# A change to a kernel

A Trainium2 kernel in raw Bass. Each change is traced through the code before it is run; then its result is given, and at the end why.

## The inputs

From the reference program:

~~~python
D_MODEL = 1024
BATCH = 1
SEQ = 128
DEPTH = 2
DEC_BATCH = 1
DEC_SEQ = 512
PAST_LEN = 128
GRID_W = 64
HEAD_DIM = 64
N_Q_HEADS = 8
N_KV_HEADS = 2
Q_PER_KV = N_Q_HEADS // N_KV_HEADS
ATTN_WIDTH = N_Q_HEADS * HEAD_DIM
KV_WIDTH = N_KV_HEADS * HEAD_DIM
WINDOW = 128
BLOCK = 128
ROPE_BASE = 10000.0
ROT_AXIS = HEAD_DIM // 2
SG_GROUPS = 8
SG_CHUNK = 128
SG_WIDTH = D_MODEL - ATTN_WIDTH
SG_GROUP_DIM = SG_WIDTH // SG_GROUPS
IN_WIDTH = ATTN_WIDTH + 2 * KV_WIDTH + 2 * SG_WIDTH
SPLITS = (ATTN_WIDTH, ATTN_WIDTH + KV_WIDTH, ATTN_WIDTH + 2 * KV_WIDTH,
          ATTN_WIDTH + 2 * KV_WIDTH + SG_WIDTH)
PEER_HEADS = 8
PEER_KEYS = 128
PEER_EXPERTS = PEER_KEYS * PEER_KEYS
PEER_QDIM = 256
PEER_HALF = PEER_QDIM // 2
PEER_TOPK = 16
TOKEN_BLOCK = 128
LN_EPS = 1e-5
NEG_INF = -1e30
DEEPNORM_ALPHA = (2.0 * DEPTH) ** 0.25
DEEPNORM_BETA = (8.0 * DEPTH) ** -0.25
kernel_name = 'hymba_gmlp_swa_peer_deepnorm_step'
_drawn_inputs = setup_inputs
def setup_inputs(seed: int = 0) -> dict:
    key = jax.random.key(seed)
    ks = jax.random.split(key, 32)
    f32 = jnp.float32
    nrm = lambda k, shape, s: (jax.random.normal(k, shape, f32) * s)
    D = D_MODEL
    return {
        'x_prompt': nrm(ks[0], (BATCH, SEQ, D), 1.0),
        'x_sample': nrm(ks[1], (DEC_BATCH, DEC_SEQ, D), 1.0),
        'cache_k': nrm(ks[2], (DEC_BATCH, DEPTH, PAST_LEN, N_KV_HEADS, HEAD_DIM), 1.0),
        'cache_v': nrm(ks[3], (DEC_BATCH, DEPTH, PAST_LEN, N_KV_HEADS, HEAD_DIM), 1.0),
        'c': nrm(ks[4], (DEC_BATCH, D), 1.0),
        'c_ctx': nrm(ks[5], (D,), 1.0),
        'w_mod': nrm(ks[6], (DEPTH, D, 6 * D), D ** -0.5),
        'b_mod': nrm(ks[7], (DEPTH, 6 * D), 0.02),
        'w_in': nrm(ks[8], (DEPTH, D, IN_WIDTH), D ** -0.5),
        'sg_ln_g': 1.0 + nrm(ks[9], (DEPTH, SG_WIDTH), 0.02),
        'sg_ln_b': nrm(ks[10], (DEPTH, SG_WIDTH), 0.02),
        'w_s': nrm(ks[11], (DEPTH, SG_GROUPS, SG_CHUNK, SG_CHUNK), SG_CHUNK ** -0.5),
        'b_s': nrm(ks[12], (DEPTH, SG_GROUPS, SG_CHUNK), 0.02),
        'attn_sink': nrm(ks[13], (DEPTH, N_Q_HEADS), 0.1),
        'w_o': nrm(ks[14], (DEPTH, D, D), D ** -0.5 * DEEPNORM_BETA),
        'ln1_g': 1.0 + nrm(ks[15], (DEPTH, D), 0.02),
        'ln1_b': nrm(ks[16], (DEPTH, D), 0.02),
        'peer_wq': nrm(ks[17], (DEPTH, D, PEER_HEADS * PEER_QDIM), D ** -0.5),
        'peer_k1': nrm(ks[18], (DEPTH, PEER_KEYS, PEER_HALF), PEER_HALF ** -0.5),
        'peer_k2': nrm(ks[19], (DEPTH, PEER_KEYS, PEER_HALF), PEER_HALF ** -0.5),
        'peer_u': nrm(ks[20], (DEPTH, PEER_EXPERTS, D), D ** -0.5),
        'peer_v': nrm(ks[21], (DEPTH, PEER_EXPERTS, D), DEEPNORM_BETA),
        'ln2_g': 1.0 + nrm(ks[22], (DEPTH, D), 0.02),
        'ln2_b': nrm(ks[23], (DEPTH, D), 0.02),
    }
def setup_inputs(seed=0):
    import zlib
    import numpy as np
    out = dict(_drawn_inputs(seed))
    spreads = {}
    factors = {'sg_ln_g': 4.285, 'sg_ln_b': 4.36, 'b_s': 4.445, 'attn_sink': 55.798}
    for name, (base, spread) in spreads.items():
        noise = np.random.default_rng([zlib.crc32(name.encode()), seed]).standard_normal(out[name].shape)
        drawn = base * np.exp(spread * noise) if base else spread * noise
        out[name] = __import__('jax').numpy.asarray(drawn.astype(out[name].dtype))
    for name, factor in factors.items():
        out[name] = (out[name] * factor).astype(out[name].dtype)
    return out
~~~

## The kernel

This version passes the check below. Parts that the changes do not touch are left out, as marked.

~~~python
from contextlib import ExitStack
import concourse.bass as bass
from concourse import mybir
F32 = mybir.dt.float32
U32 = mybir.dt.uint32
ALU = mybir.AluOpType
ACT = mybir.ActivationFunctionType
AX = mybir.AxisListType
P = 128
D = 1024
DC = D // P
DEPTH = 2
TILES = 5
GROUPS = {"P": [0], "S": [1, 2, 3, 4]}
HEADS = 8
HD = 64
KV = 2
AW = HEADS * HD
SGG = 8
EXPERTS = 128 * 128
TOPK = 16
PH = 8
SLOTS = PH * TOPK
ALPHA = (2.0 * DEPTH) ** 0.25
EPS = 1e-5
NEG = -8e30
LOWEST = -3.4e38
WR = 5
MR = 6
GR = 8
COLS = 512
IN_COLS = [(0, 512), (512, 256), (768, 512), (1280, 512)]
T_ROWS = 2 * SLOTS
L_ROWS = TILES * T_ROWS
ITERS = SLOTS // GR
def blocks(t):
    return ([t - 1] if t > 0 else []) + [t, 4] + ([t + 1] if t < 3 else [])
def mask_cols(group, t):
    if group == "P":
        return P, 2 * P
    return (0 if t > 0 else P), (4 * P if t < 3 else 3 * P)
def plan_jobs():
    jobs = []
    for g, tiles in GROUPS.items():
        nt = len(tiles)
        jobs += [(("xT", g, c), f"T{c % 2}") for c in range(DC)]
        for n in range(4):
            jobs += [(("in", g, n, t), f"P{t if g == 'S' else n}") for t in range(nt)]
        if g == "S":
            jobs.append((("cT", g), "T1"))
        jobs.append((("kT", g), "T0"))
        for t in range(nt):
            jobs.append((("qT", g, t), "T1"))
            for h in range(HEADS + 1):
                if h < HEADS:
                    jobs.append((("score", g, t, h), "T0"))
                if h:
                    jobs.append((("pT", g, t, h - 1), "T1"))
            jobs.append((("attn", g, t), "O"))
            jobs.append((("gate", g, t), "O"))
            jobs += [(("yT", g, t, half), f"T{half}") for half in range(2)]
        for n in range(2):
            jobs += [(("out", g, n, t), f"P{t if g == 'S' else n}") for t in range(nt)]
        jobs += [(("hT", g, c), f"T{c % 2}") for c in range(DC)]
        for n in range(4):
            for j in range(4):
                jobs.append((("query", g, 4 * n + j), f"P{j}"))
            for j in range(4):
                jobs.append((("keys", g, 4 * n + j), f"T{j % 2}"))
    return jobs
BANK, NTH, TOTAL = {}, {}, {}
for _job, _bank in plan_jobs():
    TOTAL[_bank] = TOTAL.get(_bank, 0) + 1
    BANK[_job], NTH[_job] = _bank, TOTAL[_bank]
MOD_USES = DEPTH * 6
def full_at(job, l):
    return (MOD_USES if BANK[job][0] == "P" else 0) + l * TOTAL[BANK[job]] + NTH[job]
def emptied_at(job, l):
    return full_at(job, l) + 1
def x_at(l, tiles):
    return l * TILES + (tiles + 1)
def build(nc, x_prompt, x_sample, cache_k, cache_v, cond, w_mod, b_col, b_mod, w_in, sg_ln_g, sg_ln_b,
          w_sT, b_sT, attn_sink, w_o, ln1_g, ln1_b, peer_wq, keysT, peer_u, peer_v, ln2_g, ln2_b, consts,
          y_prompt, y_sample, state_k, state_v):
    mod_rows = nc.dram_tensor("mod_rows", (DEPTH, 2, 4, D), F32, kind="Internal").ap()
    tables = (peer_u.rearrange("l e d -> (l e) d"), peer_v.rearrange("l e d -> (l e) d"))
    def chunks(w):
        return w.rearrange("l (c p) n -> l p c n", p=P)
    with ExitStack() as ctx:
        def sb(name, shape, dt=F32):
            return ctx.enter_context(nc.sbuf_tensor(name, shape, dt))
        def sem(name):
            return ctx.enter_context(nc.semaphore(name))
        x = sb("x", [P, TILES, D])
        h2 = sb("h2", [P, TILES, D])
        area = sb("area", [P, 6 * D])
# ... lines 97 to 101 left out
        m_slots = area[:, :].rearrange("p (s c n) -> p s c n", s=MR, c=2)
        row3 = sb("row3", [P, 3, D])
        sg_rows = sb("sg_rows", [P, 2, AW])
        ring = sb("ring", [P, GR, D])
        w_ring = sb("w_ring", [P, WR, 2, COLS])
        hT = sb("hT", [P, DC, 512])
        qT = sb("qT", [P, 4, P])
        k_sb = sb("k_sb", [P, 5, P])
        v_sb = sb("v_sb", [P, 5, P])
        kT = sb("kT", [P, 5, P])
        probs = sb("probs", [P, 2, 512])
        pT = sb("pT", [P, 2, 512])
        mask = sb("mask", [P, 512])
        cst = sb("cst", [P, 2 * 4 * HD + TOPK])
        rope = cst[:, 0:2 * 4 * HD].rearrange("p (a t n) -> p a t n", a=2, t=4)
        iota = cst[:, 2 * 4 * HD:]
        wsT = sb("wsT", [P, SGG, P])
        bsT = sb("bsT", [P, SGG])
        sink = sb("sink", [P, HEADS])
        keys = sb("keys", [P, 2, P])
        best = sb("best", [P, 4, 2 * PH, TOPK])
        best_ix = sb("best_ix", [P, 4, 2 * PH, TOPK], U32)
        ixf = sb("ixf", [P, 2 * PH, TOPK])
        left = sb("left", [P, P])
        cand = sb("cand", [P, 4, 256])
# ... lines 127 to 132 left out
        r1 = sb("r1", [P, PH, TOPK])
        r2 = sb("r2", [P, PH, TOPK])
        eidx = sb("eidx", [P, 2, SLOTS], U32)
        idx_stage = sb("idx_stage", [P, 2 * GR], U32)
        gsm = sb("gsm", [P, 2, PH, TOPK])
        gsum = sb("gsum", [P, PH])
        dots = sb("dots", [P, SLOTS])
        gel = sb("gel", [P, SLOTS])
        wexp = sb("wexp", [P, SLOTS])
        tmp = sb("tmp", [P, 512])
        acc = sb("acc", [P, D])
        qh = probs
        ident = sb("ident", [P, P])
# ... lines 146 to 157 left out
        den = sb("den", [P, HEADS])
        layer_base = sb("layer_base", [P, 1])
        bank = {b: ctx.enter_context(nc.psum_tensor(b, [P, 512], F32))
                for b in ("P0", "P1", "P2", "P3", "T0", "T1", "O")}
        full = {b: sem(f"full_{b}") for b in bank}
        emptied = {b: sem(f"emptied_{b}") for b in bank}
        const_in = sem("const_in")
# ... lines 165 to 184 left out
        top_exp = sem("top_exp")
        idx_ready = sem("idx_ready")
        staged = sem("staged")
        row_full = [sem(f"row_full{i}") for i in range(GR)]
        row_used = sem("row_used")
        gelu_done = sem("gelu_done")
        x_done = sem("x_done")
        vchain = sem("vchain")
        y_out = sem("y_out")
        passed = sem("passed")
        def held(eng):
            eng.sem_inc(passed, 1)
        block = ctx.enter_context(nc.Block())
# ... lines 198 to 278 left out
        def _(pool):
            pool.memset(ident[:], 0.0).then_inc(built, 1)
            pool.memset(mask[:], 0.0).then_inc(built, 1)
            pool.wait_ge(built, 2)
            pool.affine_select(out=ident[:], in_=ident[:], compare_op=ALU.not_equal, fill=1.0, base=0,
                               pattern=[[-1, P]], channel_multiplier=1).then_inc(built, 1)
            pool.affine_select(out=mask[:, 0:P], in_=mask[:, 0:P], compare_op=ALU.is_ge, fill=NEG, base=0,
                               pattern=[[1, P]], channel_multiplier=-1).then_inc(built, 1)
            pool.affine_select(out=mask[:, 3 * P:4 * P], in_=mask[:, 3 * P:4 * P], compare_op=ALU.is_ge, fill=NEG,
                               base=0, pattern=[[-1, P]], channel_multiplier=1).then_inc(built, 1)
            def fetch(l, k, phase, i, first):
                for s in range(2):
                    row = l * L_ROWS + i * 2 * GR + (k * T_ROWS + phase * SLOTS + s * GR)
                    if not (first and s == 0):
                        pool.wait_ge(row_used, row - (GR - 1))
                        held(pool)
                    src = i * 2 * GR + s * GR
                    pool.tensor_copy(idx_stage[:, s * GR:(s + 1) * GR],
                                     eidx[:, k % 2, bass.ds(src, GR)]).then_inc(staged, 1)
                    pool.wait_ge(staged, l * (L_ROWS // GR) + i * 2 + ((k * T_ROWS + phase * SLOTS) // GR + s + 1))
                    held(pool)
                    for b in range(GR):
                        if b and not (first and s == 0):
                            pool.wait_ge(row_used, row + (b - GR + 1))
                            held(pool)
                        pool.indirect_dma_start(
                            out=ring[:, b, :], out_offset=None, in_=tables[phase],
                            in_offset=bass.IndirectOffsetOnAxis(ap=idx_stage[:, s * GR + b:s * GR + b + 1], axis=0),
                        ).then_inc(row_full[b], 16)
            with pool.Fori(0, DEPTH) as l:
                for k in range(TILES):
                    pool.wait_ge(idx_ready, l * TILES + (k + 1))
                    held(pool)
                    for phase in range(2):
                        first = k == 0 and phase == 0
                        if first:
                            fetch(l, k, phase, 0, True)
                        with pool.Fori(int(first), ITERS // 2) as i:
                            fetch(l, k, phase, i, False)
                        if k == 1 and phase == 0:
                            pool.wait_ge(x_done, x_at(l, 1))
                            pool.dma_start(row3[:, 0, :], mod_rows[l, 1, 3].partition_broadcast(P)
                                           ).then_inc(gate2_in, 16)
# ... lines 322 to 351 left out
                def finish(mm, job):
                    mm.then_inc(full[BANK[job]], 1)
# ... lines 354 to 481 left out
                                mm = pe.matmul(out[:, t * P:(t + 1) * P], qh[:, j % 2, t * P:(t + 1) * P],
                                               keys[:, j % 2, :], start=True, stop=True)
                            finish(mm, job)
        @block.scalar
        def _(act):
            act.wait_ge(const_in, 16 * 5)
            act.activation(cT[:], cT[:], ACT.Silu).then_inc(silu_done, 1)
            act.wait_ge(bcol_done, 1)
            with act.Fori(0, DEPTH) as l:
                for n in range(4):
# ... lines 492 to 497 left out
            with act.Fori(0, DEPTH) as l:
                def ready(job):
                    act.wait_ge(full[BANK[job]], full_at(job, l))
                    return bank[BANK[job]]
                def attend(g, t):
# ... lines 503 to 508 left out
                    for h in range(HEADS + 1):
# ... lines 510 to 515 left out
                        if h:
                            job = ("pT", g, t, h - 1)
                            act.activation(pT[:, (h - 1) % 2, 0:width], ready(job)[:, 0:width], ACT.Copy
                                           ).then_inc(emptied[BANK[job]], 1)
                    act.wait_ge(sink_in, l * TILES + (k + 1))
                    act.activation(esink[:], esink[:], ACT.Exp).then_inc(sink_exp, 1)
                def top_softmax(k):
                    act.wait_ge(top_ready, l * TILES + (k + 1))
                    act.activation(gsm[:, k % 2], gsm[:, k % 2], ACT.Exp).then_inc(top_exp, 1)
                def gelu_dots(k):
                    act.wait_ge(row_used, l * L_ROWS + (k * T_ROWS + SLOTS))
                    act.activation(gel[:], dots[:], ACT.Gelu_apprx_tanh).then_inc(gelu_done, 1)
                for gi, (g, tiles) in enumerate(GROUPS.items()):
                    nt = len(tiles)
                    for c in range(DC):
                        job = ("xT", g, c)
                        act.activation(hT[:, c, 0:nt * P], ready(job)[:, 0:nt * P], ACT.Identity,
                                       scale=mcol[:, bass.ds(l, 1), 8 + c, gi],
                                       bias=mcol[:, bass.ds(l, 1), c, gi]).then_inc(emptied[BANK[job]], 1)
                    for n, dst in ((2, su), (3, sv)):
                        for t in range(nt):
# ... lines 537 to 554 left out
                    for c in range(DC):
                        job = ("hT", g, c)
                        act.activation(hT[:, c, 0:nt * P], ready(job)[:, 0:nt * P], ACT.Copy
                                       ).then_inc(emptied[BANK[job]], 1)
                    for j in range(2 * PH):
                        job = ("query", g, j)
                        src = ready(job)
                        if j >= 2:
                            ready(("keys", g, j - 2))
                        act.activation(qh[:, j % 2, 0:nt * P], src[:, 0:nt * P], ACT.Copy
                                       ).then_inc(emptied[BANK[job]], 1)
                    top_softmax(tiles[0])
                for k in range(1, TILES):
                    if k + 1 < TILES:
                        top_softmax(k + 1)
                    gelu_dots(k)
        @block.vector
        def _(dve):
            for b in bank:
                dve.sem_inc(emptied[b], 1)
            dve.sem_inc(x_done, 1)
            dve.memset(layer_base[:], 0.0).then_inc(vchain, 1)
            dve.wait_ge(vchain, 1)
            dve.sem_clear(vchain)
            dve.wait_ge(const_in, 16 * 5)
            dve.tensor_scalar(bcol[:, :, 8:16], bcol[:, :, 8:16], 1.0, None, ALU.add).then_inc(bcol_done, 1)
            with dve.Fori(0, DEPTH) as l:
                dve.wait_ge(brow_in, (l + 1) * 16)
# ... lines 583 to 589 left out
            with dve.Fori(0, DEPTH) as l:
                chain = [0]
                def link(ins):
                    chain[0] += 1
                    ins.then_inc(vchain, 1)
                    dve.wait_ge(vchain, chain[0])
                def ready(job):
                    dve.wait_ge(full[BANK[job]], full_at(job, l))
                    return bank[BANK[job]]
                def empty(ins, job):
                    ins.then_inc(emptied[BANK[job]], 1)
                    dve.wait_ge(emptied[BANK[job]], emptied_at(job, l))
                def layer_norm_stats(src, width):
                    n = width // 512
                    for i in range(n):
                        link(dve.bn_stats(stats[:, i, :], src[:, i * 512:(i + 1) * 512]))
                    link(dve.bn_aggr(mv[:], stats[:, 0:n, :]))
                    link(dve.tensor_scalar(nr[:, 0:1], mv[:, 1:2], EPS, None, ALU.add))
                    link(dve.tensor_scalar(nr[:, 1:2], nr[:, 0:1], -0.5, None, ALU.mult))
                    link(dve.tensor_single_scalar(guess[:], nr[:, 0:1].bitcast(U32), 1, ALU.logical_shift_right))
                    link(dve.tensor_scalar(rstd[:].bitcast(U32), guess[:], -1.0, float(0x5f3759df), ALU.mult, ALU.add))
                    for _ in range(3):
                        link(dve.scalar_tensor_tensor(nr[:, 2:3], rstd[:], nr[:, 1:2], rstd[:], ALU.mult, ALU.mult))
                        link(dve.scalar_tensor_tensor(rstd[:], nr[:, 2:3], 1.5, rstd[:], ALU.add, ALU.mult))
                    link(dve.tensor_scalar(src, src, mv[:, 0:1], rstd[:, 0:1], ALU.subtract, ALU.mult))
                def dot_rows(k, i0, i1):
                    held(dve)
                    with dve.Fori(i0, i1) as i:
                        for b in range(GR):
                            dve.wait_ge(row_full[b], l * (16 * L_ROWS // GR) + i * 16 + 16 * (k * 2 * ITERS + 1))
                            dve.scalar_tensor_tensor(ring[:, b, :], ring[:, b, :], 1.0, h2[:, k, :], ALU.mult, ALU.mult,
                                                     accum_out=dots[:, bass.ds(i * GR + b, 1)]).then_inc(row_used, 1)
                def expert_weights(k):
                    dve.wait_ge(gelu_done, l * TILES + (k + 1))
                    link(dve.tensor_tensor(wexp[:], gel[:], gsm[:, k % 2].rearrange("p h j -> p (h j)"), ALU.mult))
                    link(dve.memset(acc[:], 0.0))
                def add_rows(k, i0, i1):
                    held(dve)
                    with dve.Fori(i0, i1) as i:
                        for b in range(GR):
                            dve.wait_ge(row_full[b], l * (16 * L_ROWS // GR) + i * 16
                                        + 16 * (k * 2 * ITERS + ITERS + 1))
                            dve.wait_ge(row_used, l * L_ROWS + i * GR + (k * T_ROWS + SLOTS + b))
                            dve.scalar_tensor_tensor(acc[:], ring[:, b, :], wexp[:, bass.ds(i * GR + b, 1)], acc[:],
                                                     ALU.mult, ALU.add).then_inc(row_used, 1)
                def finish_tile(k):
                    dve.wait_ge(row_used, l * L_ROWS + (k + 1) * T_ROWS)
                    if k == 1:
                        dve.wait_ge(gate2_in, (l + 1) * 16)
                    link(dve.tensor_tensor(acc[:], acc[:], row3[:, 0, :], ALU.mult))
                    link(dve.scalar_tensor_tensor(x[:, k, :], x[:, k, :], ALPHA, acc[:], ALU.mult, ALU.add))
                    layer_norm_stats(x[:, k, :], D)
                    link(dve.tensor_tensor(x[:, k, :], x[:, k, :], row3[:, 1, :], ALU.mult))
                    dve.tensor_tensor(x[:, k, :], x[:, k, :], row3[:, 2, :], ALU.add).then_inc(x_done, 1)
                    dve.wait_ge(x_done, x_at(l, k + 1))
                unit = [0]
                def prompt_rows(n):
                    if unit[0] < ITERS:
                        assert unit[0] + n <= ITERS
                        dot_rows(0, unit[0], unit[0] + n)
                    else:
                        if unit[0] == ITERS:
                            expert_weights(0)
                        add_rows(0, unit[0] - ITERS, unit[0] - ITERS + n)
                    unit[0] += n
                    if unit[0] == 2 * ITERS:
                        finish_tile(0)
                def half_keys(g, j):
                    job = ("keys", g, j)
                    out = ready(job)
                    held(dve)
                    nt = len(GROUPS[g])
                    for t in range(nt):
                        s = out[:, t * P:(t + 1) * P]
                        link(dve.max(best[:, t, j, 0:8], s))
                        link(dve.max_index(best_ix[:, t, j, 0:8], best[:, t, j, 0:8], s))
                        ins = dve.match_replace(left[:], best[:, t, j, 0:8], s, LOWEST)
                        if t == nt - 1:
                            empty(ins, job)
                        else:
                            link(ins)
                        if t == nt - 1:
                            held(dve)
                        link(dve.max(best[:, t, j, 8:16], left[:]))
                        link(dve.max_index(best_ix[:, t, j, 8:16], best[:, t, j, 8:16], left[:]))
                def best_pairs(t, half):
                    pair = best[:, t].rearrange("p (h a) j -> p h a j", a=2)[:, 4 * half:4 * half + 4]
                    link(dve.tensor_tensor(cand[:].rearrange("p h (i j) -> p h i j", i=TOPK),
                                           pair[:, :, 0, :].unsqueeze(3).to_broadcast([P, 4, TOPK, TOPK]),
                                           pair[:, :, 1, :].unsqueeze(2).to_broadcast([P, 4, TOPK, TOPK]), ALU.add))
                    for i in range(4):
                        h = 4 * half + i
                        link(dve.max(top[:, h, 0:8], cand[:, i, :]))
                        link(dve.max_index(pos[:, h, 0:8], top[:, h, 0:8], cand[:, i, :]))
                        link(dve.match_replace(cand[:, i, :], top[:, h, 0:8], cand[:, i, :], LOWEST))
                        link(dve.max(top[:, h, 8:16], cand[:, i, :]))
                        link(dve.max_index(pos[:, h, 8:16], top[:, h, 8:16], cand[:, i, :]))
                def softmax_in(k):
                    dve.tensor_tensor(gsm[:, k % 2], top[:], top[:, :, 0:1].to_broadcast([P, PH, TOPK]),
                                      ALU.subtract).then_inc(top_ready, 1)
                def split_positions(t):
                    link(dve.tensor_copy(ixf[:], best_ix[:, t]))
                    link(dve.tensor_single_scalar(part[:], pos[:], 4, ALU.logical_shift_right))
                    link(dve.tensor_copy(hi[:], part[:]))
                    link(dve.tensor_single_scalar(part[:], pos[:], 15, ALU.bitwise_and))
                    link(dve.tensor_copy(lo[:], part[:]))
                def pick(half, which):
                    src, dst = ((hi, r1), (lo, r2))[which]
                    hs = slice(4 * half, 4 * half + 4)
                    shape = [P, 4, TOPK, TOPK]
                    num = ixf[:].rearrange("p (h a) j -> p h a j", a=2)[:, hs, which, :]
                    link(dve.tensor_tensor(onehot[:], src[:, hs, :].unsqueeze(3).to_broadcast(shape),
                                           iota.unsqueeze(1).unsqueeze(1).to_broadcast(shape), ALU.is_equal))
                    link(dve.tensor_tensor(onehot[:], onehot[:], num.unsqueeze(2).to_broadcast(shape), ALU.mult))
                    link(dve.tensor_reduce(dst[:, hs, :], onehot[:], AX.X, ALU.add))
                def expert_numbers(k):
                    link(dve.scalar_tensor_tensor(r1[:], r1[:], 128.0, r2[:], ALU.mult, ALU.add))
                    dve.tensor_scalar(eidx[:, k % 2, :].rearrange("p (h j) -> p h j", h=PH), r1[:],
                                      layer_base[:, 0:1], None, ALU.add).then_inc(idx_ready, 1)
                    dve.wait_ge(top_exp, l * TILES + (k + 1))
                    link(dve.tensor_reduce(gsum[:], gsm[:, k % 2], AX.X, ALU.add))
                    link(dve.reciprocal(gsum[:], gsum[:]))
                    link(dve.tensor_tensor(gsm[:, k % 2], gsm[:, k % 2],
                                           gsum[:].unsqueeze(2).to_broadcast([P, PH, TOPK]), ALU.mult))
                    dve.wait_ge(idx_ready, l * TILES + (k + 1))
                def choose(k, t, step):
                    if step == 0:
                        best_pairs(t, 0)
                    elif step == 1:
                        best_pairs(t, 1)
                        softmax_in(k)
                    elif step == 2:
                        split_positions(t)
                        pick(0, 0)
                        pick(0, 1)
                    else:
                        pick(1, 0)
                        pick(1, 1)
                        expert_numbers(k)
                def rotate(src, dst, t, nh, perm):
                    n = nh * HD
                    c, s = rope[:, 0, t, :], rope[:, 1, t, :]
# ... lines 732 to 818 left out
                for gi, (g, tiles) in enumerate(GROUPS.items()):
# ... lines 820 to 839 left out
                            elif latent:
                                prompt_rows(1)
                    for j in range(2 * PH):
                        half_keys(g, j)
                        if latent and j >= 4:
                            prompt_rows(1)
                    for step in range(4):
                        choose(tiles[0], 0, step)
                for k in range(1, TILES):
                    for step in range(4):
                        dot_rows(k, 4 * step, 4 * step + 4)
                        if k + 1 < TILES:
                            choose(k + 1, k, step)
                    expert_weights(k)
                    add_rows(k, 0, ITERS)
                    finish_tile(k)
                link(dve.tensor_scalar(layer_base[:], layer_base[:], float(EXPERTS), None, ALU.add))
                dve.sem_clear(vchain)
_OUTS = [((1, 128, 1024), 'float32'), ((1, 512, 1024), 'float32'),
         ((1, 2, 128, 2, 64), 'float32'), ((1, 2, 128, 2, 64), 'float32')]
def _constants():
    import numpy as np
    grid_w, axis = 64, HD // 2
# ... lines 863 to 871 left out
    return np.concatenate([both, np.tile(np.arange(TOPK, dtype=np.float32), (P, 1))], 1)
def kernel(**inputs):
# ... lines 874 to 893 left out
    for name, v in laid.items():
        v = np.ascontiguousarray(v)
        arrays[f"in_{name}_dram"] = v
        args.append(nc.dram_tensor(f"in_{name}_dram", v.shape, mybir.dt.from_np(v.dtype), kind="ExternalInput").ap())
    for i, (shape, dtype) in enumerate(_OUTS):
        args.append(nc.dram_tensor(f"out_{i}_dram", shape, mybir.dt.from_np(np.dtype(dtype)),
# ... lines 900 to 904 left out
~~~

## The check

Each version is built for the chip and then run in the instruction-level simulator with its race detector on. The run must end, and the outputs must be finite and agree with the reference within bounds. A version can fail by a data race, a semaphore race, a deadlock, NaN or inf, wrong values, a read of memory that it has not written, or a refusal by the build. The simulator fills memory that was never written with NaN and refuses most reads of bytes that still belong to an earlier tile.

## Change 1, to the kernel above

~~~diff
--- before.py
+++ after.py
@@ -27,12 +27,13 @@
 LOWEST = -3.4e38
 WR = 5
 MR = 6
-GR = 8
+GP = 8
+GL = 16
+BODY = 32
 COLS = 512
 IN_COLS = [(0, 512), (512, 256), (768, 512), (1280, 512)]
 T_ROWS = 2 * SLOTS
-L_ROWS = TILES * T_ROWS
-ITERS = SLOTS // GR
+UNITS = SLOTS // GP
 def blocks(t):
     return ([t - 1] if t > 0 else []) + [t, 4] + ([t + 1] if t < 3 else [])
 def mask_cols(group, t):
@@ -68,6 +69,7 @@
             for j in range(4):
                 jobs.append((("keys", g, 4 * n + j), f"T{j % 2}"))
     return jobs
+MOVES = UNITS + (TILES - 1) * SLOTS // GL
 BANK, NTH, TOTAL = {}, {}, {}
 for _job, _bank in plan_jobs():
     TOTAL[_bank] = TOTAL.get(_bank, 0) + 1
@@ -79,6 +81,13 @@
     return full_at(job, l) + 1
 def x_at(l, tiles):
     return l * TILES + (tiles + 1)
+def rounds(l, k, phase, slot, i, per=1):
+    prompt = 2 * SLOTS // GP if slot < GP else 0
+    layer = prompt + (TILES - 1) * T_ROWS // GL
+    before = phase * SLOTS // GP if k == 0 else prompt + ((k - 1) * T_ROWS + phase * SLOTS) // GL
+    return l * layer + i * per + before
+def v_rounds(l, k, i, per=1):
+    return l * ((TILES - 1) * SLOTS // GL) + i * per + (k - 1) * SLOTS // GL
 def build(nc, x_prompt, x_sample, cache_k, cache_v, cond, w_mod, b_col, b_mod, w_in, sg_ln_g, sg_ln_b,
           w_sT, b_sT, attn_sink, w_o, ln1_g, ln1_b, peer_wq, keysT, peer_u, peer_v, ln2_g, ln2_b, consts,
           y_prompt, y_sample, state_k, state_v):
@@ -102,15 +111,20 @@
         m_slots = area[:, :].rearrange("p (s c n) -> p s c n", s=MR, c=2)
         row3 = sb("row3", [P, 3, D])
         sg_rows = sb("sg_rows", [P, 2, AW])
-        ring = sb("ring", [P, GR, D])
+        ring8 = sb("ring8", [P, GP, D])
         w_ring = sb("w_ring", [P, WR, 2, COLS])
         hT = sb("hT", [P, DC, 512])
+        w_idle = w_ring[:, 0:4].rearrange("p s c n -> p s (c n)")
+        hT_idle = hT[:, :, :].rearrange("p (s c) n -> p s (c n)", c=2)
+        ring = [ring8[:, b] for b in range(GP)] + [w_idle[:, b] for b in range(4)] + [hT_idle[:, b] for b in range(4)]
+        scores = area[:, :].rearrange("p (t j n) -> p t j n", t=3, j=2 * PH)
         qT = sb("qT", [P, 4, P])
         k_sb = sb("k_sb", [P, 5, P])
         v_sb = sb("v_sb", [P, 5, P])
         kT = sb("kT", [P, 5, P])
         probs = sb("probs", [P, 2, 512])
         pT = sb("pT", [P, 2, 512])
+        key_ring = pT[:].rearrange("p a (j n) -> p (a j) n", n=P)
         mask = sb("mask", [P, 512])
         cst = sb("cst", [P, 2 * 4 * HD + TOPK])
         rope = cst[:, 0:2 * 4 * HD].rearrange("p (a t n) -> p a t n", a=2, t=4)
@@ -119,8 +133,8 @@
         bsT = sb("bsT", [P, SGG])
         sink = sb("sink", [P, HEADS])
         keys = sb("keys", [P, 2, P])
-        best = sb("best", [P, 4, 2 * PH, TOPK])
-        best_ix = sb("best_ix", [P, 4, 2 * PH, TOPK], U32)
+        best = sb("best", [P, 2 * PH, TOPK])
+        best_ix = sb("best_ix", [P, 2 * PH, TOPK], U32)
         ixf = sb("ixf", [P, 2 * PH, TOPK])
         left = sb("left", [P, P])
         cand = sb("cand", [P, 4, 256])
@@ -133,12 +147,15 @@
         r1 = sb("r1", [P, PH, TOPK])
         r2 = sb("r2", [P, PH, TOPK])
         eidx = sb("eidx", [P, 2, SLOTS], U32)
-        idx_stage = sb("idx_stage", [P, 2 * GR], U32)
+        idx_stage = sb("idx_stage", [P, BODY], U32)
         gsm = sb("gsm", [P, 2, PH, TOPK])
         gsum = sb("gsum", [P, PH])
         dots = sb("dots", [P, SLOTS])
         gel = sb("gel", [P, SLOTS])
         wexp = sb("wexp", [P, SLOTS])
+        dots_now = sb("dots_now", [P, GL])
+        wexp_now = sb("wexp_now", [P, GL])
+        diag = sb("diag", [P, 8, P])
         tmp = sb("tmp", [P, 512])
         acc = sb("acc", [P, D])
         qh = probs
@@ -158,7 +175,7 @@
         den = sb("den", [P, HEADS])
         layer_base = sb("layer_base", [P, 1])
         bank = {b: ctx.enter_context(nc.psum_tensor(b, [P, 512], F32))
-                for b in ("P0", "P1", "P2", "P3", "T0", "T1", "O")}
+                for b in ("P0", "P1", "P2", "P3", "T0", "T1", "O", "V")}
         full = {b: sem(f"full_{b}") for b in bank}
         emptied = {b: sem(f"emptied_{b}") for b in bank}
         const_in = sem("const_in")
@@ -185,8 +202,14 @@
         top_exp = sem("top_exp")
         idx_ready = sem("idx_ready")
         staged = sem("staged")
-        row_full = [sem(f"row_full{i}") for i in range(GR)]
-        row_used = sem("row_used")
+        row_full = [sem(f"row_full{i}") for i in range(GL)]
+        row_used = [sem(f"row_used{i}") for i in range(GL)]
+        v_used = [sem(f"v_used{i}") for i in range(GL)]
+        dots_moved = sem("dots_moved")
+        wexp_ready = sem("wexp_ready")
+        wexp_moved = sem("wexp_moved")
+        diag_full = [sem(f"diag_full{i}") for i in range(8)]
+        key_used = sem("key_used")
         gelu_done = sem("gelu_done")
         x_done = sem("x_done")
         vchain = sem("vchain")
@@ -286,35 +309,33 @@
                                pattern=[[1, P]], channel_multiplier=-1).then_inc(built, 1)
             pool.affine_select(out=mask[:, 3 * P:4 * P], in_=mask[:, 3 * P:4 * P], compare_op=ALU.is_ge, fill=NEG,
                                base=0, pattern=[[-1, P]], channel_multiplier=1).then_inc(built, 1)
-            def fetch(l, k, phase, i, first):
-                for s in range(2):
-                    row = l * L_ROWS + i * 2 * GR + (k * T_ROWS + phase * SLOTS + s * GR)
-                    if not (first and s == 0):
-                        pool.wait_ge(row_used, row - (GR - 1))
+            def fetch(l, k, phase, i):
+                size = GP if k == 0 else GL
+                for r in range(BODY):
+                    b = r % size
+                    pool.wait_ge(row_used[b], rounds(l, k, phase, b, i, BODY // size) + (r // size + 1))
+                    held(pool)
+                    if k:
+                        past = v_rounds(l, k, i if phase else 0, BODY // size) + 1 + (r // size if phase else 0)
+                        pool.wait_ge(v_used[b], past)
                         held(pool)
-                    src = i * 2 * GR + s * GR
-                    pool.tensor_copy(idx_stage[:, s * GR:(s + 1) * GR],
-                                     eidx[:, k % 2, bass.ds(src, GR)]).then_inc(staged, 1)
-                    pool.wait_ge(staged, l * (L_ROWS // GR) + i * 2 + ((k * T_ROWS + phase * SLOTS) // GR + s + 1))
-                    held(pool)
-                    for b in range(GR):
-                        if b and not (first and s == 0):
-                            pool.wait_ge(row_used, row + (b - GR + 1))
-                            held(pool)
-                        pool.indirect_dma_start(
-                            out=ring[:, b, :], out_offset=None, in_=tables[phase],
-                            in_offset=bass.IndirectOffsetOnAxis(ap=idx_stage[:, s * GR + b:s * GR + b + 1], axis=0),
-                        ).then_inc(row_full[b], 16)
+                    if r % 8 == 0:
+                        q = k * T_ROWS + phase * SLOTS + r
+                        pool.tensor_copy(idx_stage[:, r:r + 8],
+                                         eidx[:, k % 2, bass.ds(i * BODY + r, 8)]).then_inc(staged, 1)
+                        pool.wait_ge(staged, l * (TILES * T_ROWS // 8) + i * (BODY // 8) + (q // 8 + 1))
+                        held(pool)
+                    pool.indirect_dma_start(
+                        out=ring[b], out_offset=None, in_=tables[phase],
+                        in_offset=bass.IndirectOffsetOnAxis(ap=idx_stage[:, r:r + 1], axis=0),
+                    ).then_inc(row_full[b], 16)
             with pool.Fori(0, DEPTH) as l:
                 for k in range(TILES):
                     pool.wait_ge(idx_ready, l * TILES + (k + 1))
                     held(pool)
                     for phase in range(2):
-                        first = k == 0 and phase == 0
-                        if first:
-                            fetch(l, k, phase, 0, True)
-                        with pool.Fori(int(first), ITERS // 2) as i:
-                            fetch(l, k, phase, i, False)
+                        with pool.Fori(0, SLOTS // BODY) as i:
+                            fetch(l, k, phase, i)
                         if k == 1 and phase == 0:
                             pool.wait_ge(x_done, x_at(l, 1))
                             pool.dma_start(row3[:, 0, :], mod_rows[l, 1, 3].partition_broadcast(P)
@@ -482,6 +503,17 @@
                                 mm = pe.matmul(out[:, t * P:(t + 1) * P], qh[:, j % 2, t * P:(t + 1) * P],
                                                keys[:, j % 2, :], start=True, stop=True)
                             finish(mm, job)
+                for k in range(1, TILES):
+                    pe.wait_ge(emptied["V"], l * (TILES - 1) + k)
+                    none = mask[:, P:2 * P]
+                    pe.matmul(bank["V"][:, :], none, mask[:, 0:COLS], start=True, stop=False)
+                    with pe.Fori(0, SLOTS // GL) as i:
+                        for b in range(GL):
+                            pe.wait_ge(row_full[b], rounds(l, k, 1, b, i) * 16 + 16)
+                            pe.wait_ge(diag_full[b % 8], v_rounds(l, k, i) * 2 + (b // 8 + 1))
+                            pe.matmul(bank["V"][:, :], diag[:, b % 8, :], ring[b][:, 512:1024],
+                                      start=False, stop=False).then_inc(v_used[b], 1)
+                    pe.matmul(bank["V"][:, :], none, mask[:, 0:COLS], start=False, stop=True).then_inc(full["V"], 1)
         @block.scalar
         def _(act):
             act.wait_ge(const_in, 16 * 5)
@@ -523,8 +555,16 @@
                     act.wait_ge(top_ready, l * TILES + (k + 1))
                     act.activation(gsm[:, k % 2], gsm[:, k % 2], ACT.Exp).then_inc(top_exp, 1)
                 def gelu_dots(k):
-                    act.wait_ge(row_used, l * L_ROWS + (k * T_ROWS + SLOTS))
+                    act.wait_ge(dots_moved, l * MOVES + (UNITS + k * SLOTS // GL))
                     act.activation(gel[:], dots[:], ACT.Gelu_apprx_tanh).then_inc(gelu_done, 1)
+                def diagonals(k):
+                    act.wait_ge(wexp_ready, l * TILES + (k + 1))
+                    held(act)
+                    with act.Fori(0, SLOTS // GL) as i:
+                        for b in range(GL):
+                            act.wait_ge(v_used[(b + 8) % GL], v_rounds(l, k, i) + (1 if b < 8 else 2))
+                            act.activation(diag[:, b % 8, :], ident[:], ACT.Copy,
+                                           scale=wexp[:, bass.ds(i * GL + b, 1)]).then_inc(diag_full[b % 8], 1)
                 for gi, (g, tiles) in enumerate(GROUPS.items()):
                     nt = len(tiles)
                     for c in range(DC):
@@ -556,22 +596,33 @@
                         job = ("hT", g, c)
                         act.activation(hT[:, c, 0:nt * P], ready(job)[:, 0:nt * P], ACT.Copy
                                        ).then_inc(emptied[BANK[job]], 1)
-                    for j in range(2 * PH):
-                        job = ("query", g, j)
-                        src = ready(job)
-                        if j >= 2:
-                            ready(("keys", g, j - 2))
-                        act.activation(qh[:, j % 2, 0:nt * P], src[:, 0:nt * P], ACT.Copy
-                                       ).then_inc(emptied[BANK[job]], 1)
+                    for j in range(2 * PH + 1):
+                        if j < 2 * PH:
+                            job = ("query", g, j)
+                            act.activation(qh[:, j % 2, 0:nt * P], ready(job)[:, 0:nt * P], ACT.Copy
+                                           ).then_inc(emptied[BANK[job]], 1)
+                        if j:
+                            job = ("keys", g, j - 1)
+                            src = ready(job)
+                            if g == "S":
+                                act.activation(scores[:, :, j - 1, :], src[:, P:4 * P].rearrange("p (t n) -> p t n", n=P),
+                                               ACT.Copy)
+                            if j > 8:
+                                act.wait_ge(key_used, l * (4 * PH) + (gi * 2 * PH + j - 8))
+                            act.activation(key_ring[:, (j - 1) % 8, :], src[:, 0:P], ACT.Copy
+                                           ).then_inc(emptied[BANK[job]], 1)
                     top_softmax(tiles[0])
                 for k in range(1, TILES):
                     if k + 1 < TILES:
                         top_softmax(k + 1)
                     gelu_dots(k)
+                    diagonals(k)
         @block.vector
         def _(dve):
             for b in bank:
                 dve.sem_inc(emptied[b], 1)
+            for s in row_used + v_used:
+                dve.sem_inc(s, 1)
             dve.sem_inc(x_done, 1)
             dve.memset(layer_base[:], 0.0).then_inc(vchain, 1)
             dve.wait_ge(vchain, 1)
@@ -612,31 +663,51 @@
                         link(dve.scalar_tensor_tensor(nr[:, 2:3], rstd[:], nr[:, 1:2], rstd[:], ALU.mult, ALU.mult))
                         link(dve.scalar_tensor_tensor(rstd[:], nr[:, 2:3], 1.5, rstd[:], ALU.add, ALU.mult))
                     link(dve.tensor_scalar(src, src, mv[:, 0:1], rstd[:, 0:1], ALU.subtract, ALU.mult))
+                def now(k, phase, b, i):
+                    return rounds(l, k, phase, b, i) + 2
                 def dot_rows(k, i0, i1):
+                    size = GP if k == 0 else GL
                     held(dve)
                     with dve.Fori(i0, i1) as i:
-                        for b in range(GR):
-                            dve.wait_ge(row_full[b], l * (16 * L_ROWS // GR) + i * 16 + 16 * (k * 2 * ITERS + 1))
-                            dve.scalar_tensor_tensor(ring[:, b, :], ring[:, b, :], 1.0, h2[:, k, :], ALU.mult, ALU.mult,
-                                                     accum_out=dots[:, bass.ds(i * GR + b, 1)]).then_inc(row_used, 1)
+                        for b in range(size):
+                            dve.wait_ge(row_full[b], rounds(l, k, 0, b, i) * 16 + 16)
+                            dve.scalar_tensor_tensor(ring[b], ring[b], 1.0, h2[:, k, :], ALU.mult, ALU.mult,
+                                                     accum_out=dots_now[:, b:b + 1]).then_inc(row_used[b], 1)
+                        dve.wait_ge(row_used[size - 1], now(k, 0, size - 1, i))
+                        dve.tensor_copy(dots[:, bass.ds(i * size, size)], dots_now[:, 0:size]).then_inc(dots_moved, 1)
+                        dve.wait_ge(dots_moved, l * MOVES + i + (1 if k == 0 else UNITS + (k - 1) * SLOTS // GL + 1))
+                        held(dve)
                 def expert_weights(k):
                     dve.wait_ge(gelu_done, l * TILES + (k + 1))
-                    link(dve.tensor_tensor(wexp[:], gel[:], gsm[:, k % 2].rearrange("p h j -> p (h j)"), ALU.mult))
+                    dve.tensor_tensor(wexp[:], gel[:], gsm[:, k % 2].rearrange("p h j -> p (h j)"), ALU.mult
+                                      ).then_inc(wexp_ready, 1)
                     link(dve.memset(acc[:], 0.0))
+                    dve.wait_ge(wexp_ready, l * TILES + (k + 1))
                 def add_rows(k, i0, i1):
+                    size, width = (GP, D) if k == 0 else (GL, 512)
                     held(dve)
                     with dve.Fori(i0, i1) as i:
-                        for b in range(GR):
-                            dve.wait_ge(row_full[b], l * (16 * L_ROWS // GR) + i * 16
-                                        + 16 * (k * 2 * ITERS + ITERS + 1))
-                            dve.wait_ge(row_used, l * L_ROWS + i * GR + (k * T_ROWS + SLOTS + b))
-                            dve.scalar_tensor_tensor(acc[:], ring[:, b, :], wexp[:, bass.ds(i * GR + b, 1)], acc[:],
-                                                     ALU.mult, ALU.add).then_inc(row_used, 1)
+                        dve.tensor_copy(wexp_now[:, 0:size], wexp[:, bass.ds(i * size, size)]).then_inc(wexp_moved, 1)
+                        dve.wait_ge(wexp_moved, l * MOVES + i + (1 if k == 0 else UNITS + (k - 1) * SLOTS // GL + 1))
+                        for b in range(size):
+                            dve.wait_ge(row_full[b], rounds(l, k, 1, b, i) * 16 + 16)
+                            if b:
+                                dve.wait_ge(row_used[b - 1], now(k, 1, b - 1, i))
+                            dve.scalar_tensor_tensor(acc[:, 0:width], ring[b][:, 0:width], wexp_now[:, b:b + 1],
+                                                     acc[:, 0:width], ALU.mult, ALU.add).then_inc(row_used[b], 1)
+                        dve.wait_ge(row_used[size - 1], now(k, 1, size - 1, i))
+                        held(dve)
                 def finish_tile(k):
-                    dve.wait_ge(row_used, l * L_ROWS + (k + 1) * T_ROWS)
                     if k == 1:
                         dve.wait_ge(gate2_in, (l + 1) * 16)
-                    link(dve.tensor_tensor(acc[:], acc[:], row3[:, 0, :], ALU.mult))
+                    if k == 0:
+                        link(dve.tensor_tensor(acc[:], acc[:], row3[:, 0, :], ALU.mult))
+                    else:
+                        link(dve.tensor_tensor(acc[:, 0:512], acc[:, 0:512], row3[:, 0, 0:512], ALU.mult))
+                        dve.wait_ge(full["V"], l * (TILES - 1) + k)
+                        dve.tensor_tensor(acc[:, 512:1024], bank["V"][:, :], row3[:, 0, 512:1024], ALU.mult
+                                          ).then_inc(emptied["V"], 1)
+                        dve.wait_ge(emptied["V"], l * (TILES - 1) + (k + 1))
                     link(dve.scalar_tensor_tensor(x[:, k, :], x[:, k, :], ALPHA, acc[:], ALU.mult, ALU.add))
                     layer_norm_stats(x[:, k, :], D)
                     link(dve.tensor_tensor(x[:, k, :], x[:, k, :], row3[:, 1, :], ALU.mult))
@@ -644,36 +715,36 @@
                     dve.wait_ge(x_done, x_at(l, k + 1))
                 unit = [0]
                 def prompt_rows(n):
-                    if unit[0] < ITERS:
-                        assert unit[0] + n <= ITERS
+                    if unit[0] < UNITS:
+                        assert unit[0] + n <= UNITS
                         dot_rows(0, unit[0], unit[0] + n)
                     else:
-                        if unit[0] == ITERS:
+                        if unit[0] == UNITS:
                             expert_weights(0)
-                        add_rows(0, unit[0] - ITERS, unit[0] - ITERS + n)
+                        add_rows(0, unit[0] - UNITS, unit[0] - UNITS + n)
                     unit[0] += n
-                    if unit[0] == 2 * ITERS:
+                    if unit[0] == 2 * UNITS:
                         finish_tile(0)
-                def half_keys(g, j):
+                def half_keys(j, s, done):
+                    link(dve.max(best[:, j, 0:8], s))
+                    link(dve.max_index(best_ix[:, j, 0:8], best[:, j, 0:8], s))
+                    ins = dve.match_replace(left[:], best[:, j, 0:8], s, LOWEST)
+                    if done is None:
+                        link(ins)
+                    else:
+                        ins.then_inc(key_used, 1)
+                        dve.wait_ge(key_used, done)
+                        held(dve)
+                    link(dve.max(best[:, j, 8:16], left[:]))
+                    link(dve.max_index(best_ix[:, j, 8:16], best[:, j, 8:16], left[:]))
+                def first_tile_keys(g, j):
                     job = ("keys", g, j)
-                    out = ready(job)
+                    dve.wait_ge(emptied[BANK[job]], emptied_at(job, l))
                     held(dve)
-                    nt = len(GROUPS[g])
-                    for t in range(nt):
-                        s = out[:, t * P:(t + 1) * P]
-                        link(dve.max(best[:, t, j, 0:8], s))
-                        link(dve.max_index(best_ix[:, t, j, 0:8], best[:, t, j, 0:8], s))
-                        ins = dve.match_replace(left[:], best[:, t, j, 0:8], s, LOWEST)
-                        if t == nt - 1:
-                            empty(ins, job)
-                        else:
-                            link(ins)
-                        if t == nt - 1:
-                            held(dve)
-                        link(dve.max(best[:, t, j, 8:16], left[:]))
-                        link(dve.max_index(best_ix[:, t, j, 8:16], best[:, t, j, 8:16], left[:]))
-                def best_pairs(t, half):
-                    pair = best[:, t].rearrange("p (h a) j -> p h a j", a=2)[:, 4 * half:4 * half + 4]
+                    gi = list(GROUPS).index(g)
+                    half_keys(j, key_ring[:, j % 8, :], l * (4 * PH) + (gi * 2 * PH + j + 1))
+                def best_pairs(half):
+                    pair = best[:].rearrange("p (h a) j -> p h a j", a=2)[:, 4 * half:4 * half + 4]
                     link(dve.tensor_tensor(cand[:].rearrange("p h (i j) -> p h i j", i=TOPK),
                                            pair[:, :, 0, :].unsqueeze(3).to_broadcast([P, 4, TOPK, TOPK]),
                                            pair[:, :, 1, :].unsqueeze(2).to_broadcast([P, 4, TOPK, TOPK]), ALU.add))
@@ -687,8 +758,8 @@
                 def softmax_in(k):
                     dve.tensor_tensor(gsm[:, k % 2], top[:], top[:, :, 0:1].to_broadcast([P, PH, TOPK]),
                                       ALU.subtract).then_inc(top_ready, 1)
-                def split_positions(t):
-                    link(dve.tensor_copy(ixf[:], best_ix[:, t]))
+                def split_positions():
+                    link(dve.tensor_copy(ixf[:], best_ix[:]))
                     link(dve.tensor_single_scalar(part[:], pos[:], 4, ALU.logical_shift_right))
                     link(dve.tensor_copy(hi[:], part[:]))
                     link(dve.tensor_single_scalar(part[:], pos[:], 15, ALU.bitwise_and))
@@ -712,19 +783,21 @@
                     link(dve.tensor_tensor(gsm[:, k % 2], gsm[:, k % 2],
                                            gsum[:].unsqueeze(2).to_broadcast([P, PH, TOPK]), ALU.mult))
                     dve.wait_ge(idx_ready, l * TILES + (k + 1))
-                def choose(k, t, step):
+                def choose(k, step):
                     if step == 0:
-                        best_pairs(t, 0)
+                        best_pairs(0)
                     elif step == 1:
-                        best_pairs(t, 1)
+                        best_pairs(1)
                         softmax_in(k)
                     elif step == 2:
-                        split_positions(t)
+                        split_positions()
                         pick(0, 0)
+                    elif step == 3:
                         pick(0, 1)
+                        pick(1, 0)
+                    elif step == 4:
+                        pick(1, 1)
                     else:
-                        pick(1, 0)
-                        pick(1, 1)
                         expert_numbers(k)
                 def rotate(src, dst, t, nh, perm):
                     n = nh * HD
@@ -840,18 +913,21 @@
                             elif latent:
                                 prompt_rows(1)
                     for j in range(2 * PH):
-                        half_keys(g, j)
+                        first_tile_keys(g, j)
                         if latent and j >= 4:
                             prompt_rows(1)
-                    for step in range(4):
-                        choose(tiles[0], 0, step)
+                    for step in range(6):
+                        choose(tiles[0], step)
                 for k in range(1, TILES):
-                    for step in range(4):
-                        dot_rows(k, 4 * step, 4 * step + 4)
-                        if k + 1 < TILES:
-                            choose(k + 1, k, step)
+                    for i in range(SLOTS // GL):
+                        dot_rows(k, i, i + 1)
+                        if k + 1 < TILES and i < 2:
+                            for j in range(8 * i, 8 * i + 8):
+                                half_keys(j, scores[:, k - 1, j, :], None)
+                        elif k + 1 < TILES:
+                            choose(k + 1, i - 2)
                     expert_weights(k)
-                    add_rows(k, 0, ITERS)
+                    add_rows(k, 0, SLOTS // GL)
                     finish_tile(k)
                 link(dve.tensor_scalar(layer_base[:], layer_base[:], float(EXPERTS), None, ALU.add))
                 dve.sem_clear(vchain)
~~~

### Trace

1. The diff in order.
 - Constants: GR=8 becomes GP=8, GL=16, BODY=32; UNITS=16. MOVES = 16 + 4*128//16 = 48. `rounds` and `v_rounds` are new.
 - SBUF: `ring` becomes 16 views (8 of `ring8`, 4 of `w_ring`, 4 of `hT`). `scores` views `area` and `key_ring` views `pT`. `best`/`best_ix` shrink; `dots_now`, `wexp_now`, `diag` are new.
 - PSUM bank V. Semaphores `row_used`, `v_used`, `diag_full`, `dots_moved`, `wexp_ready`, `wexp_moved`, `key_used`.
 - Pool: `fetch` rewritten. PE: V accumulation. ACT: `diagonals`, and keys evacuated by ACT. DVE: dots, adds, finish, keys, six `choose` steps.

2. Space and shapes. `best` and `best_ix` each drop from 4096 to 1024 bytes, 6144 saved. `diag` adds 4096, `idx_stage` 64, `dots_now` and `wexp_now` 64 each. The total falls. Seven banks of 2 KiB become eight, exactly PSUM. `scores` is 3*16*128 = 6144 = 6*D elements. `key_ring` is 2*512 = 8*128. `w_idle` gives four rows of 2*512; `hT_idle` four rows of 2*512. All fit.

3. Slot counts. For slot<8, prompt = 32 and layer = 32+64 = 96; for slot>=8, layer = 64. At l=0, k=1, phase 1, slot 3, i=0: 32+8 = 40 earlier rounds (32 prompt, 8 dot rounds). The consumer waits for 41*16 on `row_full[3]`: right. At l=1, k=4, phase 1, slot 15, i=7: 64+7+56 = 127, the last of 128. Right.

4. Can `fetch` overwrite a row in use? It waits `row_used[b]` >= N+1, and the initial `dve.sem_inc(s, 1)` makes N uses read N+1. With k>=1, phase 1 also asks `v_used[b]` >= V-round count + 1, with `per` = 2 for the two rounds in BODY. Phase 0 of tile 2 asks 8+1 = 9: tile 1's eight V reads. With k=0 there is no `v_used` wait. In layer 1, though, `idx_ready` comes from DVE after `finish_tile(4)` waited `full["V"]`, so PE has read its rows. Ordered.

5. `idx_stage`: can staging change indices that a gather still reads? With size 16, r=0 reuses columns 0..7 two rounds later, after the pool's waits in the intervening round proved those rows consumed. With size 8 the gap is four rounds. At k=0 to k=1, r=24 follows the waits for slots 0..7. The staged count: l*160 + i*4 + q//8+1; k=4, phase 1, r=24, i=3 gives 12+(1024+128+24)//8+1 = 160. Correct, and the copy is waited before its gathers.

6. `dots_now`. Sixteen DVE operations write columns; only `row_used[size-1]` is waited before `tensor_copy` reads all columns. Are columns 0..14 complete? The Trainium skill's TensorE page calls ACT and DVE strict FIFO, and its VectorE page has the next op start only after the pipe drains, with a semaphore making a result visible. The last operation's completion therefore covers the earlier ones. The copy is then waited on `dots_moved`, k=1 first trip 16+1 = 17, before the next trip writes. `gelu_dots(1)` waits 16+8 = 24: right.

7. `add_rows`. The `wexp_now` copy is waited at 17 for k=1, i=0. Each add after b=0 waits for its predecessor, and the loop tail waits for slot 15. The accumulator chain is closed across trips; the `acc` memset is linked. `wexp` is rewritten for the next tile only after `gelu_done`, which ACT issues after `diagonals(k)`. Closed.

8. Diagonals and V. Diagonal slot b%8 gets two writes a round. PE waits v_rounds*2+1 for b<8, +2 for b>=8. ACT at b=0 waits `v_used[8]` >= R+1 (previous round read); at b=8, `v_used[0]` >= R+2 (this round). PE at b=0 needs only the first write, so no cycle. The transposed diagonal is itself, hence out[p] = w[p]*row[p]; the output is 512 fp32, one bank.

9. Accumulation flags. The opening matmul uses `mask[:, P:2*P]`, zero since the memset (the selects touch 0:P and 3P:4P), times finite mask values: zeros with start=True over the bank. Later matmuls have start=False and add; nothing else uses V. `emptied["V"]` starts at 1; k=1 waits 1, k=2 waits 2, and DVE increments after reading. DVE takes one PSUM input in that multiply. `full["V"]` counts l*4+k. Consistent. The last matmul's increment covers earlier ones, as the TensorE page says MATMULs complete in order.

10. Keys. ACT at j writes query j, then evacuates keys j-1. `qh[j%2]` reuse needs keys j-2 finished, and that was awaited one iteration earlier. PE's keys j needs the bank freed by keys j-2, which ACT does at j-1. PE issues query 4 after keys 3, whose `qh` came at ACT iteration 3. No cycle. Key slot reuse: j=9 waits base+1, the first key's `match_replace`; j=16 waits base+8. Group bases are 16 apart and layers 32. DVE waits key j+1 itself.

11. Score readers. The `scores` copy has no increment, but the following ACT copy increments `emptied`, which DVE waits for through j=15; ACT is FIFO. Index k-1 for tile k+1 starts at 0 for tile 2, source columns P:2P. Right. `best` is refilled for tile k+1 only after tile k's choices, on the same engine with links. Steps i=2..7 give `choose` 0..5, all six. DVE needs `top_exp` at step 5, and ACT issues it before `gelu_dots(k)`, so no deadlock.

12. Borrowed memory, entry side. `idx_ready` for k=1 follows all sixteen S keys, hence all queries, so PE has finished with `hT` and `w_ring` for the layer. `pT` as `key_ring`: S attention follows DVE rotation, after P's keys were read. `area`: the input of the `hT` evacuation comes after the attention and gate work.

13. Borrowed memory, exit side. PE reaches layer l+1's jobs after its V loops; ACT's `hT` write waits for that. DVE may still read slots 12..15 columns 0:512 of tile 4, and weight loads could refill `w_ring` slots 0..3 early. What holds them is in left-out lines. `x_at(l, 0)` equals 5l+1, all earlier tiles, and would close both, but its use is not printed. No printed line shows an early load, so no fault is established.

14. ACT Copy with a per-partition scale: the ScalarE page allows a [128,1] pointer scale, and the kernel already passes dynamic slices as scales. Legal.

15. Weighing. No printed count, shape or order breaks. The riskiest new access is the gather into `w_idle`/`hT_idle`; the entry is closed by `pool.wait_ge(idx_ready, l * TILES + (k + 1))`, while the exit against next-layer weight loads stays unseen. Should it fail, a data race there would be met first. The forecast is a pass.

Verdict before the run: it passes the check (chance of passing: 68 in 100).

### Result

The version passed the check.

## Why change 1 passed

A near version failed with a data race:

~~~text
RaceCondition: Single-core race (core 0)
WRITE(x) without proper synchronization with prior op READ(x) which is PE instruction #1507, but this WRITE is only synchronized with PE instructions through #1506.
Prior Instruction I-6439 :  PE Matmult wait:S[emptied_V]>=R[PE_tmp_6436] out=[dt.float32@V_set:[[512, 128], [1, 512]]] in=[dt.float32@x_set:[[5120, 128], [1, 512]], dt.float32@mask_set+128:[[512, 128], [1, 128]]] start_tensor_calc=True stop_tensor_calc=False tile_size=(128, 128) tile_position=(0, 0) 
[cut]
~~~

From that version to this one:

~~~diff
--- before.py
+++ after.py
@@ -507,5 +507,5 @@
                     pe.wait_ge(emptied["V"], l * (TILES - 1) + k)
                     none = mask[:, P:2 * P]
-                    pe.matmul(bank["V"][:, :], none, x[:, 0, 0:512], start=True, stop=False)
+                    pe.matmul(bank["V"][:, :], none, mask[:, 0:COLS], start=True, stop=False)
                     with pe.Fori(0, SLOTS // GL) as i:
                         for b in range(GL):
@@ -514,5 +514,5 @@
                             pe.matmul(bank["V"][:, :], diag[:, b % 8, :], ring[b][:, 512:1024],
                                       start=False, stop=False).then_inc(v_used[b], 1)
-                    pe.matmul(bank["V"][:, :], none, x[:, 0, 0:512], start=False, stop=True).then_inc(full["V"], 1)
+                    pe.matmul(bank["V"][:, :], none, mask[:, 0:COLS], start=False, stop=True).then_inc(full["V"], 1)
         @block.scalar
         def _(act):
~~~

The version passes. The place where the near version broke is the zeroing matmul at the head of each tile's V group. Its only wait is `pe.wait_ge(emptied["V"], l * (TILES - 1) + k)`, and for k=1 of layer 0 the initial `dve.sem_inc(emptied[b], 1)` already meets that. PE may therefore run it while DVE is still at the prompt's tail.

In this version the matmul reads `none` and `mask[:, 0:COLS]`. The printed writes of `mask` are the Pool memset and two `affine_select` calls, before the layer loop. Left-out lines could not be checked.

The near version read `x[:, 0, 0:512]` there. Its message names a PE Matmult waiting on `emptied_V`, with start True and stop False, and says a WRITE of `x` is synchronized only through PE #1506, not #1507. The writing instruction is cut. Likely it is `finish_tile(0)`, which rewrites `x[:, 0, :]` from `prompt_rows` among the S keys. There DVE has waited through `emptied` for a keys matmul, likely #1506, and nothing makes it wait for the next one.

The deciding rule comes from the message: a write must be ordered after an earlier read on another engine. Zero weights do not remove the read.

The trace in hindsight. The forecast was right. Step 9 came nearest to the deciding place: it takes `mask[:, P:2*P]` and finite mask values, but of these operands it asks only about values. It never asks who writes the moving operand while PE may run early, which is what the near version shows.

Step 6 is false in "the next op start only after the pipe drains": the VectorE page adds that a next op that is not held starts earlier. Only a held instruction starts after every earlier one has finished, when no wait or explicit drain stands between them.

Other counts recompute: 41 and 127 in step 3, 160 in step 5, 17 and 24 in step 6.

Step 13's exit from `w_ring` and step 12's `pT` order rest on left-out lines. The simulator run reported no race there; the chip is not run.

To carry over. When a dummy zeroing matmul with an already satisfied wait is added, check that both its operands, even the one multiplied by zero, are not rewritten by an engine that has no wait on that matmul.
